# A change to a kernel

A Trainium2 kernel in raw Bass. Each change is traced through the code before it is run; then its result is given, and at the end why.

## The inputs

From the reference program:

~~~python
D_MODEL = 1024
BATCH = 1
SEQ = 256
DEPTH = 2
PLE_DIM = 256
N_MIXERS = 2
D_FF = 2816
FFN_HALF = 0.5
MLA_HEADS = 16
MLA_Q_RANK = 512
MLA_KV_RANK = 256
MLA_NOPE = 64
MLA_ROPE = 32
MLA_V = 64
ROPE_THETA = 10000.0
FOX_HEADS = 16
FOX_HEAD_DIM = 64
Q_BLOCK = 128
EPS = 1e-6
N_MLA_LAYERS = (DEPTH + N_MIXERS - 1) // N_MIXERS
N_FOX_LAYERS = DEPTH // N_MIXERS
DEPTH_2 = 1
BRANCH_W = D_MODEL // 2
POOL_WINDOWS = (2, 4, 8, 16)
N_POOL_GROUPS = len(POOL_WINDOWS)
POOL_GROUP_W = BRANCH_W // N_POOL_GROUPS
DILATED_GROUPS = ((128, 1), (512, 4), (2048, 16))
N_ATT_GROUPS = len(DILATED_GROUPS)
HEAD_DIM = 64
HEADS_PER_GROUP = BRANCH_W // HEAD_DIM
N_ATT_HEADS = N_ATT_GROUPS * HEADS_PER_GROUP
QKV_W = N_ATT_HEADS * HEAD_DIM
NUM_BUCKETS = 32
MAX_DISTANCE = 1024
IN_W = 2 * BRANCH_W + 3 * QKV_W + BRANCH_W + 2 * D_MODEL
RMS_EPS = 1e-6
NEG_INF = -1e30
_drawn_inputs = setup_inputs
def setup_inputs(seed=0):
    out = dict(first_inputs(seed))
    for name, value in second_inputs(seed + 1).items():
        if name != "x":
            out[name + "_2"] = value
    return out
def setup_inputs(seed=0):
    import zlib
    import numpy as np
    out = dict(_drawn_inputs(seed))
    spreads = {}
    factors = {'mla_g_q_lat': 3.292,
     'mla_g_qn': 3.404,
     'mla_g_kn': 3.43,
     'fox_g_qn': 3.068,
     'fox_g_kn': 2.706,
     'norm_gain_2': 3.971,
     'b_gate_2': 28.701,
     'rel_bias_2': 4.641,
     'pool_scale_2': 3.137}
    for name, (base, spread) in spreads.items():
        noise = np.random.default_rng([zlib.crc32(name.encode()), seed]).standard_normal(out[name].shape)
        drawn = base * np.exp(spread * noise) if base else spread * noise
        out[name] = __import__('jax').numpy.asarray(drawn.astype(out[name].dtype))
    for name, factor in factors.items():
        out[name] = (out[name] * factor).astype(out[name].dtype)
    return out
~~~

## The kernel

This version passes the check below. Parts that the changes do not touch are left out, as marked.

~~~python
from contextlib import ExitStack
import numpy as np
import concourse.bass as bass
from concourse import mybir
F32 = mybir.dt.float32
F32R = mybir.dt.float32r
BF16 = mybir.dt.bfloat16
I32 = mybir.dt.int32
ALU = mybir.AluOpType
ACT = mybir.ActivationFunctionType
AX = mybir.AxisListType.X
P = 128
S = 256
NT = S // P
D = 1024
DK = D // P
# ... lines 17 to 19 left out
H = 16
QR, KVR, ROPE, NOPE = 512, 256, 32, 64
DQ = NOPE + ROPE
# ... lines 23 to 27 left out
RING = 4
GC = 2048
# ... lines 30 to 49 left out
def plan():
    sizes = {
        "norm": (0, 0, (1, 1, 1, 1), (4, 4, 4, 4)),
# ... lines 53 to 59 stand in the diff
               tuple([n + 2 * (b == 3) for b, n in enumerate(U_FILLS)])),
    }
    order = [("n0", "norm"), ("f0", "ffn_t"), ("n1", "norm"), ("mla", "mla"), ("n2", "norm"),
             ("f1", "ffn_p"), ("n3", "norm"), ("p0", "ple"), ("n4", "norm"), ("f2", "ffn"), ("n5", "norm"),
# ... lines 64 to 75 left out
PLAN, NGROUPS = plan()
QUAD = 32
# ... lines 78 to 81 left out
def heads_at():
    before = {"mla": (1, 1, 1, 0), "fox": (0, 0, 0, 3), "b2": (0, 0, 0, 2)}
# ... lines 84 to 97 stand in the diff
FOX_BLOCKS = ((0, 0), (1, 1), (1, 0))
FOX_SPLITS = (8, 10, 12, 16)
# ... lines 100 to 103 left out
def build(nc, I, out):
    with ExitStack() as ctx:
        def sem(name):
            return ctx.enter_context(nc.semaphore(name))
# ... lines 108 to 115 left out
        wh = sb("wh", [P, RING, GC], F32R)
        wl = sb("wl", [P, RING, GC], F32R)
# ... lines 118 to 121 left out
        xl = sb("xl", [P, DK, S], F32R)
# ... lines 123 to 137 left out
        lrs = sb("lrs", [P, 2, NT])
# ... lines 139 to 150 left out
            def x(name, shape, dt=F32, offset=None):
                n = int(np.prod(shape[1:])) * (2 if dt == BF16 else 4)
                o = at[0] if offset is None else offset
                at[0] = max(at[0], o + (n + 31) // 32 * 32)
                return nc.alloc_sbuf_tensor_at(name, list(shape), dt, offset=XB + o)
# ... lines 156 to 168 left out
        qn = x("qn", [P, NT, H * DQ])
        kn = x("kn", [P, NT, H * DQ])
        vn = x("vn", [P, NT, H * HD])
        lat = x("lat", [P, NT, QR + KVR])
        o_l = NT * (H * DQ * 2 + H * HD + QR + KVR) * 4
        lh = x("lh", [P, 6, S], F32R)
        ll = x("ll", [P, 6, S], F32R)
        qkT = x("qkT", [P, 2, 2 * S], offset=o_l)
        probs = x("probs", [P, 2, 3 * P], offset=o_l + 4 * 1024)
        pT = x("pT", [P, 2, 3 * P], offset=o_l + 7 * 1024)
        sqb = x("sqb", [P, 2, H * DQ], offset=o_l + 12 * 1024)
        rt = x("rt", [P, 4, H, 16])
        kpe = x("kpe", [P, NT, ROPE])
        kpr = x("kpr", [P, NT, ROPE])
        x = region()
        x("below", [P, 1], offset=2 * (2 * FCH * S * 4) + 2 * NT * 256 * 4 + 2 * NT * 768 * 4 - 32)
# ... lines 185 to 187 left out
        tsb = x("tsb", [H8, TAB], offset=2 * (2 * FCH * S * 4) + 2 * NT * 256 * 4)
# ... lines 189 to 249 left out
        acc_t = ctx.enter_context(nc.psum_tensor("acc", [P, NT, 2, 512], F32))
        M = ctx.enter_context(nc.psum_tensor("misc", [P, 4, 512], F32))
        scratch = nc.dram_tensor("bias_by_offset", (H8, NRUN, RUN, 128), F32, kind="Internal")
        compact = nc.dram_tensor("bias_table", (H8, TAB), F32, kind="Internal")
        decay_d = nc.dram_tensor("decay_rows", (NT, H, P), F32, kind="Internal")
# ... lines 255 to 266 stand in the diff
        p_in = sem("p_in")
        raw_in = [sem(f"raw_in{i}") for i in range(RING)]
# ... lines 269 to 274 left out
        w_used = sem("w_used")
        acc_ready = sem("acc_ready")
        acc_read = [sem(f"acc_read{i}") for i in range(2)]
# ... lines 278 to 334 left out
        def acc_reads(q):
            return 2 * (q // 2) + 2
        def tile_ready(eng, q, t, g, i=0, di=0):
            if t == 0 or g is None:
                eng.wait_ge(acc_ready, q + 1 + di * i)
            else:
                eng.wait_ge(w_used, g + 1 + 2 * di * i)
# ... lines 342 to 362 left out
        def _(sp):
            def room(g, i=0):
                if g >= RING + 2:
                    sp.wait_ge(lo_done, g - RING - 1 + RING * i)
                elif g >= RING:
                    sp.wait_ge(piece_lo, 4 * (g - RING + 1))
            def fetch(g, parts, i=0):
                room(g, i)
                for dst, src in parts:
                    sp.dma_start(dst, src).then_inc(raw_in[g % RING], 16)
            def tall(g, w, row, col, n=512):
                dst = raw[:, g % RING, 0:4 * n].rearrange("p (k n) -> p k n", k=4)
                src = w[row:row + 512, col:col + n].rearrange("(k p) n -> p k n", p=P)
                fetch(g, [(dst[:, 2 * j:2 * j + 2, :], src[:, 2 * j:2 * j + 2, :]) for j in range(2)])
            def wide(g, w, row, col=0):
                dst = raw[:, g % RING, :].rearrange("p (k n) -> p k n", k=2)
                src = w[row:row + 256, col:col + D].rearrange("(k p) n -> p k n", p=P)
                fetch(g, [(dst[:, j:j + 1, :], src[:, j:j + 1, :]) for j in range(2)])
            def gate_up(g, w, k, c, i=0):
                dst = raw[:, g % RING, :].rearrange("p (k u n) -> p k u n", k=4, u=2)
# ... lines 383 to 428 left out
            for n, c in enumerate(FOX_CHUNKS):
                for k in range(2):
                    tall(g + fox_group(n) + k, I["fox_w_in"][0], 512 * k, 512 * c)
                if n == 0:
                    dst = raw[:, (g + 2) % RING, 0:DK * H].rearrange("p (k n) -> p k n", k=DK)
# ... lines 434 to 452 left out
        def rows_ready(eng, r, t):
            if r == 0:
                eng.wait_ge(x_in[t], 16)
# ... lines 456 to 462 stand in the diff
        def x_cols(x, r, k, t):
# ... lines 464 to 479 left out
        def _(pe):
# ... lines 481 to 484 left out
            def wait_group(g, i=0):
                pe.wait_ge(lo_done, g - 1 + RING * i)
            def open_acc(q, i=0):
                if q >= 2:
                    pe.wait_ge(acc_read[q % 2], acc_reads(q - 2) + 2 * i)
            def open_tile(q, t):
                if q >= 2:
                    pe.wait_ge(acc_read[q % 2], acc_reads(q - 2) - 1 + t)
# ... lines 493 to 495 left out
            def products(dst, hi, lo, rhs_h, rhs_l, first, last):
                pe.matmul(dst, hi, rhs_h, start=first, stop=False)
                pe.matmul(dst, hi, rhs_l, start=False, stop=False)
                return pe.matmul(dst, lo, rhs_h, start=False, stop=last)
            def tall_group(g, q, ah_, al_, k0, kts, n, first, last, x_wait=None):
# ... lines 501 to 512 left out
                mm.then_inc(w_used, 1)
            def wide_tile(g, q, t, ah_, al_, k0, first, last, between=None, x_wait=None):
# ... lines 515 to 532 left out
                if t == NT - 1:
                    mm.then_inc(w_used, 1)
            def wide_first(g, q, ah_, al_):
                s = g % RING
                for n in range(2):
                    for t in range(NT):
                        open_tile(q + n, t)
                        for k in range(2):
                            r = slice(k * D + n * 512, k * D + (n + 1) * 512)
                            cols = slice(t * P, (t + 1) * P)
                            mm = products(acc(q + n, t), ah_[:, k, cols], al_[:, k, cols], wh[:, s, r], wl[:, s, r],
                                          k == 0, False)
                mm.then_inc(w_used, 1)
# ... lines 546 to 592 left out
            def first_fill(name, r, g, q, n=512):
                ready = x_wait(name)
                for t in range(NT):
                    open_tile(q, t)
                    for k in range(DK):
# ... lines 598 to 611 left out
                        if t == NT - 1 and k % 4 == 3:
                            mm.then_inc(w_used, 1)
            def ffn(name, nname, r, after, r_after, with_p=None):
                g0, q0, f0, r0 = PLAN[name]
# ... lines 616 to 656 left out
            def heads(ready):
                base = HEADS["mla"][1]
                sq = PLAN["mla"][1] + S_FILL
                def turned(i):
                    ready(i)
                    tb, tn = i % 2, i // 2
                    open_m(tb, base[tb] + 2 * tn)
                    for t in range(NT):
                        turn(tb, slice(t * P, (t + 1) * P), qn[:, t, i * DQ:(i + 1) * DQ], DQ)
                    for t in range(NT):
                        mm = turn(tb, slice(S + t * P, S + (t + 1) * P), kn[:, t, i * DQ:(i + 1) * DQ], DQ)
                    mm.then_inc(m_ready[tb], 1)
                def scores(j, turn_first=None):
                    tb, tn = j % 2, j // 2
                    pe.wait_ge(m_read[tb], base[tb] + 2 * tn + 2)
                    s = j % 2
                    qT, kT = qkT[0:DQ, s, 0:S], qkT[0:DQ, s, S:2 * S]
                    open_acc(sq + j)
                    if j >= 5 and j % 2:
                        turn_first((j - 5) // 2)
                    sc = acc(sq + j, 1)
                    pe.matmul(sc[:, 0:P], qT[:, 0:P], kT[:, 0:P], start=True, stop=False)
                    pe.matmul(sc[:, 0:P], identb[:, :], causal[:, P:2 * P], start=False, stop=True)
                    pe.matmul(sc[:, P:3 * P], qT[:, P:S], kT, start=True, stop=False)
                    pe.matmul(sc[:, 2 * P:3 * P], identb[:, :], causal[:, P:2 * P],
                              start=False, stop=True).then_inc(acc_ready, 1)
                def probabilities(j):
                    pe.wait_ge(acc_read[(sq + j) % 2], acc_reads(sq + j))
                    open_m(2, base[2] + j)
                    for n in range(3):
                        mm = turn(2, slice(n * P, (n + 1) * P), probs[:, j % 2, n * P:(n + 1) * P])
                    mm.then_inc(m_ready[2], 1)
                def values(j):
# ... lines 690 to 692 left out
                    for t in range(NT):
                        for n, (col, kt) in enumerate(blocks[t]):
                            mm = pe.matmul(M[:, 3, t * HD:(t + 1) * HD], pT[:, j % 2, col * P:(col + 1) * P],
# ... lines 696 to 698 left out
                def step(i, turn_first, first_products):
# ... lines 700 to 704 left out
                        first_products((i - 7) // 2, (i - 7) % 2)
                    if 0 <= i - 2 < H:
# ... lines 707 to 721 stand in the diff
                    values(0)
                    turned(5)
                    probabilities(2)
                    values(1)
                    scores(4)
                    probabilities(3)
                    values(2)
                return begin, step
            def o_slot(k, n):
                g = PLAN["mla"][0] + 10 + k // 2
                return g % RING, slice((k % 2) * D + n * 512, (k % 2) * D + (n + 1) * 512)
            def o_weights(k, n):
                quarter = 2 * (k % 2) + n
                if k < 2 or quarter == 3:
                    wait_group(PLAN["mla"][0] + 10 + k // 2)
                else:
                    pe.wait_ge(quarter_lo, 3 * (k // 2 - 1) + quarter + 1)
            def turn_first(k):
                pe.wait_ge(m_read[3], HEADS["mla"][1][3] + 2 * k + 2)
                if k:
                    pe.wait_ge(first_lo, k)
                pe.transpose(acc(PLAN["mla"][1] + S_FILL + 2 * k + 5, 1)[:, 3 * P:4 * P], hn[:, 0, k * P:(k + 1) * P],
                             ident[:, :])
            def first_products(k, part):
                q = PLAN["mla"][1]
                hi, lo = xh[:, k, 0:P], xl[:, k, 0:P]
                if part == 0:
# ... lines 749 to 759 stand in the diff
                if part == 0:
                    return
                if k < DK - 1:
                    pe.wait_ge(first_lo, k + 1)
                else:
# ... lines 765 to 771 stand in the diff
                k = blocks[-1][1]
                pe.wait_ge(m_read[3], HEADS["mla"][1][3] + 2 * k + 2)
                open_m(b, OT_READS[b])
                for n, (t, k) in enumerate(blocks):
# ... lines 776 to 782 stand in the diff
                    pe.wait_ge(first_hi, k + 1)
                if k == 0:
                    pe.wait_ge(first_lo, 6)
                for n in range(2):
# ... lines 787 to 790 left out
                    pe.matmul(acc(fill + n, 1), xh[:, k, P:S], wh[:, s, w], start=k == 0, stop=False)
                    pe.matmul(acc(fill + n, 1), xh[:, k, P:S], wl[:, s, w], start=False, stop=False)
            def second_low(k):
                if k == 6:
                    pe.wait_ge(first_lo, 7)
                else:
                    b = 0 if k < 4 else 1 if k < 6 else 2
# ... lines 798 to 804 stand in the diff
            pe.wait_ge(ident_in, 16)
            rows_ready(pe, 0, 0)
            turn_rows("n0", 0)
            ffn("f0", "n0", 0, "n1", 1)
            g, q, f, r = PLAN["mla"]
            first_fill("n1", 1, g, q, LAT - QR)
            def turn_latents(ks, fill):
                pe.wait_ge(acc_read[fill % 2], acc_reads(fill))
# ... lines 813 to 831 left out
            def keys_values(c):
# ... lines 833 to 836 left out
                for n in range(2):
                    fill = q + MLA_KV_FILL[c] + n
                    open_acc(fill)
                    for t in range(NT):
                        for k in range(2):
                            w = slice(k * D + n * 512, k * D + (n + 1) * 512)
                            mm = products(acc(fill, t), lh[:, 4 + k, t * P:(t + 1) * P], ll[:, 4 + k, t * P:(t + 1) * P],
                                          wh[:, s, w], wl[:, s, w], k == 0, k == 1)
                        mm.then_inc(acc_ready if t == 0 else (kv_ready, w_used)[n], 1)
                    if c + n == 0:
# ... lines 847 to 853 stand in the diff
                               None if n else lambda t, k: pe.wait_ge(m_read[k // 2], r[k // 2] + 1))
            def mla_ready(i):
                if i % 8 == 0:
                    pe.wait_ge(q_rotated, i // 8 + 1)
# ... lines 858 to 865 stand in the diff
                    turn_behind(0, [(1, 0), (1, 1), (1, 2), (1, 3)])
            turn_behind(1, [(1, 4), (1, 5), (0, 6), (1, 6)])
# ... lines 868 to 886 left out
            def ple(name, nname, r, after, r_after):
# ... lines 888 to 899 left out
                wide_stage(g, q, xh, xl, DK, 0, gate_wait, None, True, 2)
# ... lines 901 to 903 left out
                for t in range(NT):
                    for n in range(2):
# ... lines 906 to 915 left out
                        mm.then_inc(acc_ready if t == 0 else (proj_ready, w_used)[n], 1)
# ... lines 917 to 920 left out
            def even(i):
                if i < PAIRS:
                    fill = q + fox_fill(1 if i < PAIRS // 2 else 4)
                    if i % (PAIRS // 2) == 0:
                        pe.wait_ge(acc_read[fill % 2], acc_reads(fill))
# ... lines 926 to 931 left out
                if 0 <= j < PAIRS:
                    fill = q + fox_fill(2 if j < PAIRS // 2 else 5)
                    if j % (PAIRS // 2) == 0:
                        pe.wait_ge(acc_read[fill % 2], acc_reads(fill))
# ... lines 936 to 985 left out
            for n in range(1, 6):
                fill = q + fox_fill(n)
                open_acc(fill)
                for k in range(2):
                    w = fox_group(n) + k
                    wait_group(g + w)
                    for half in range(2):
                        for j in range(2 * half, 2 * half + 2):
                            for t in range(NT):
                                cols, wc = slice(t * P, (t + 1) * P), slice(512 * j, 512 * j + 512)
# ... lines 996 to 1131 left out
            for c in range(len(B2_CHUNKS)):
# ... lines 1133 to 1138 left out
                for k in range(2):
# ... lines 1140 to 1144 left out
                    if w == 1:
# ... lines 1146 to 1148 left out
                        for n in range(NT):
                            dst = M[0:1, 3, n * P:(n + 1) * P].rearrange("p (a t j) -> p a t j", a=2, t=NT)
# ... lines 1151 to 1190 left out
            def half_tile(g0, fill, t, n, ah_, al_, kts, x_wait=None):
                for k in range(kts):
# ... lines 1193 to 1197 left out
                    cols = slice(t * P, (t + 1) * P)
# ... lines 1199 to 1230 left out
        def _(act):
# ... lines 1232 to 1272 left out
            def round_x(name, r, t, k):
# ... lines 1274 to 1280 left out
                act.activation(x_cols(xh, r, k, t), turned(r, k, t), ACT.Copy,
                               scale=gains[:, c:c + 1]).then_inc(xh_done, 1)
# ... lines 1283 to 1305 left out
            def ffn(name, r):
                g0, q0, f0, _ = PLAN[name]
                def silus(c, i=0):
                    q, g = q0 + c, g0 + 2 * c + 1
                    for t in range(NT):
# ... lines 1311 to 1313 left out
                        act.activation(sg[:, c % 2, t, :], acc(q, t)[:, 0:256], ACT.Silu,
                                       scale=rstd[:, t:t + 1]).then_inc(silu_done, 1)
                def round_a(c):
                    batch = [n for n, (a, b) in enumerate(BATCHES) if a <= c < b][0]
                    act.wait_ge(turned_done, len(BATCHES) * FIRST_SILU[name] + batch + 1)
                    act.activation(ah[:, 2 * c:2 * c + 2, :], aT[:, 2 * c:2 * c + 2, :], ACT.Copy).then_inc(ah_done, 1)
# ... lines 1320 to 1331 left out
                if name in ("f1", "f3"):
                    act.wait_ge(m_ready[2], f0[2] + 1)
# ... lines 1334 to 1351 left out
            def round_latents(ks):
                for k in ks:
                    act.wait_ge(m_ready[k // 2], f[k // 2] + 1)
                    c = G_QLAT + k
                    act.activation(lh[:, k, :], M[:, k // 2, (k % 2) * S:(k % 2 + 1) * S], ACT.Copy,
                                   scale=gains[:, c:c + 1]).then_inc(lh_done, 1)
# ... lines 1358 to 1371 left out
            def square_keys(c):
                act.wait_ge(table_out, 16)
                for t in range(NT):
                    for n in range(2):
                        fill = q + MLA_KV_FILL[c] + n
                        act.wait_ge(acc_read[fill % 2], acc_reads(fill))
                    act.activation(sqb[:, t, 1024 * c:1024 * c + 512].rearrange("p (h d) -> p h d", d=NOPE),
                                   kn4[:, t, 8 * c:8 * c + 8, 0:NOPE], ACT.Square).then_inc(heads_sq, 1)
# ... lines 1380 to 1388 stand in the diff
                fill = q + MLA_Q_FILL[n]
                tile_ready(act, fill, 0, g + MLA_Q[n])
                act.wait_ge(lat_rstd, 2 + 1)
                act.activation(qn[:, 0, 384 * n:384 * n + 384], acc(fill, 0)[:, 0:384], ACT.Copy,
                               scale=lrs[:, 0, 0:1]).then_inc(acc_read[fill % 2], 1)
# ... lines 1394 to 1398 left out
            queries(0)
            split_to(g + 9)
            queries(1)
# ... lines 1402 to 1405 left out
            keys_values(1, 1)
            split_to(g + 11)
# ... lines 1408 to 1414 stand in the diff
                def copy_queries(i):
                    tb, tn = i % 2, i // 2
                    act.wait_ge(m_ready[tb], f[tb] + tn + 1)
                    if i >= 2:
                        act.wait_ge(acc_ready, sq + i - 1)
                    act.activation(qkT[0:DQ, i % 2, 0:S], M[0:DQ, tb, 0:S], ACT.Copy,
                                   scale=headg[0:DQ, 0:1]).then_inc(m_read[tb], 1)
                def exponentials(j):
                    act.wait_ge(max_done, j + 1)
                    if j >= 2:
                        act.wait_ge(m_ready[2], f[2] + j - 1)
                    for t, (a, b) in enumerate(((0, P), (P, 3 * P))):
                        act.activation(probs[:, j % 2, a:b], acc(sq + j, 1)[:, a:b], ACT.Exp,
                                       bias=nmx[:, t, j:j + 1], scale=hrs[:, t, j:j + 1],
# ... lines 1429 to 1436 left out
                def begin():
                    for i in range(3):
# ... lines 1439 to 1444 stand in the diff
                    square_queries(1, 0)
                    copy_queries(5)
                    exponentials(3)
                    square_queries(1, 1)
                    split_half(0)
                    exponentials(4)
                    split_half(1)
                return begin, step
            def round_first(k):
                act.activation(xh[:, k, 0:P], acc(q + S_FILL + 2 * k + 5, 1)[:, 3 * P:4 * P], ACT.Copy)                   .then_inc(first_hi, 1)
            def round_behind(b):
                act.wait_ge(m_ready[b], OT_FILLS[b] + 1)
                if b == 0:
                    act.activation(xh[:, 0:4, P:S], M[:, 0, :].rearrange("p (k n) -> p k n", k=4), ACT.Copy)                       .then_inc(oh_done, 1)
                elif b == 1:
                    act.activation(xh[:, 6, :], M[:, 1, S:2 * S], ACT.Copy).then_inc(first_hi, 1)
                    act.activation(xh[:, 4:6, P:S], M[:, 1, 0:S].rearrange("p (k n) -> p k n", k=2), ACT.Copy)                       .then_inc(oh_done, 1)
                else:
                    act.activation(xh[:, 7, :], M[:, 2, 0:S], ACT.Copy).then_inc(first_hi, 1)
            begin, step = heads()
# ... lines 1465 to 1474 left out
            def ple(name, nname, r, after, r_after):
                g, q, _, _ = PLAN[name]
                def sigmoids(t):
                    for n in range(2):
                        tile_ready(act, q + n, t, g + 3)
                        act.activation(gate[:, t, 512 * n:512 * n + 512], acc(q + n, t), ACT.Sigmoid,
                                       scale=scaled(r, t)).then_inc(acc_read[(q + n) % 2], 1)
# ... lines 1482 to 1500 left out
            def even(i):
                if i < PAIRS:
                    act.wait_ge(m_ready[0], hf[0] + 2 * i + 1)
                    act.activation(qTf[:, :], M[:, 0, 0:S], ACT.Copy, scale=headg[:, 2:3]).then_inc(m_read[0], 1)
# ... lines 1505 to 1511 left out
                if 0 <= i - 2 < PAIRS:
                    j = i - 2
                    act.wait_ge(m_ready[2], hf[2] + 2 * j + 2)
                    act.activation(oh[:, j, :], M[:, 2, 0:S], ACT.Copy).then_inc(oh_done, 1)
            def odd(i):
                j = i - 1
                if 0 <= j < PAIRS:
                    act.wait_ge(m_ready[3], hf[3] + j + 1)
                    act.activation(pTf[:, 1, :], M[:, 3, 0:3 * P], ACT.Copy).then_inc(m_read[3], 1)
# ... lines 1521 to 1532 left out
            for n, c in enumerate(FOX_CHUNKS):
# ... lines 1534 to 1545 left out
                for t in range(NT):
# ... lines 1547 to 1549 left out
                    if c < 4:
# ... lines 1551 to 1553 left out
                        act.activation(sqf[:, m % 2, t, :], acc(fill, t), ACT.Square,
                                       scale=scaled(5, t)).then_inc(heads_sq, 1)
                    else:
                        act.activation(vf[:, t, 512 * (c - 4):512 * (c - 3)], acc(fill, t), ACT.Copy,
                                       scale=rstd[:, t:t + 1]).then_inc(acc_read[fill % 2], 1)
# ... lines 1559 to 1580 left out
            def odd(i):
                if i < NU:
                    grp, n = UNITS[i]
                    for lane in range(2):
                        act.wait_ge(max_done, H + 2 * i + lane + 1)
                        for m in range(2 if grp == 0 else 4):
                            if grp == 0:
                                t, head, cols = m, 2 * n + lane, slice(m * S, m * S + S)
                            else:
                                t, head, cols = m % 2, 4 * n + 2 * (m // 2) + lane, slice(m * P, m * P + P)
# ... lines 1591 to 1601 left out
            for c, (what, j) in enumerate(B2_CHUNKS):
# ... lines 1603 to 1648 left out
                if c == 12:
                    pf = q + B2_YAT
                    for k in range(4):
                        act.wait_ge(acc_ready, pf + 1)
                        act.activation(yah[:, k, :], acc(pf, k // 2)[:, (k % 2) * S:(k % 2 + 1) * S], ACT.Copy,
                                       scale=gains[:, G_POOL + k:G_POOL + k + 1]).then_inc(oh_done, 1)
# ... lines 1655 to 1663 left out
            for n in range(2):
                fill, cols = q + B2_OUT + n, slice(512 * n, 512 * n + 512)
# ... lines 1666 to 1673 left out
        def _(dve):
# ... lines 1675 to 1810 left out
            def ffn(name, r, after):
                g0, q0, f0, _ = PLAN[name]
# ... lines 1813 to 1825 left out
                def turned_blocks(n):
# ... lines 1827 to 1830 left out
                    for m in range(first, last):
                        i, o = m % 4, m // 4
                        src = a_n[QUAD * i:QUAD * i + QUAD, batch % 2, :, 0:256 * (b - a)]
                        dst = aT[QUAD * o:QUAD * o + QUAD, 2 * a:2 * b, :]
# ... lines 1835 to 1859 left out
                if name in ("f1", "f3"):
                    dve.wait_ge(ph_done, 1 if name == "f1" else 2)
# ... lines 1862 to 1919 left out
            def keys_values(c, n):
# ... lines 1921 to 1923 left out
                else:
                    dve.wait_ge(w_used, g + MLA_KV[c] + 1)
                dve.wait_ge(lat_rstd, 2)
                copy_kv(nc.vector, fill, 1, 2 * c + n)
            def queries(n):
                fill = q + MLA_Q_FILL[n]
                tile_ready(dve, fill, 1, g + MLA_Q[n])
                dve.wait_ge(lat_rstd, 2 + 2)
                dve.tensor_scalar(qn[:, 1, 384 * n:384 * n + 384], acc(fill, 1)[:, 0:384], lrs[:, 0, 1:2], None,
                                  ALU.mult).then_inc(acc_read[fill % 2], 1)
# ... lines 1934 to 1941 left out
            dve.wait_ge(acc_read[q % 2], acc_reads(q))
# ... lines 1943 to 1945 left out
            queries(1)
# ... lines 1947 to 1950 left out
            keys_values(1, 1)
            for t in range(NT):
# ... lines 1953 to 1959 stand in the diff
                def copy_keys(i):
                    tb, tn = i % 2, i // 2
                    dve.wait_ge(m_ready[tb], f[tb] + tn + 1)
                    if i >= 2:
                        dve.wait_ge(acc_ready, sq + i - 1)
                    dve.wait_ge(m_read[tb], r[tb] + 2 * tn + 1)
                    dve.tensor_scalar(qkT[0:DQ, i % 2, S:2 * S], M[0:DQ, tb, S:2 * S],
                                      headg[0:DQ, 1:2], None, ALU.mult).then_inc(m_read[tb], 1)
                def maxima(j):
                    dve.wait_ge(acc_ready, sq + j + 1)
                    sc = acc(sq + j, 1)
# ... lines 1971 to 1976 left out
                def copy_turned(j):
# ... lines 1978 to 1980 left out
                    dve.tensor_copy(pT[:, j % 2, :], M[:, 2, 0:3 * P]).then_inc(m_read[2], 1)
                    dve.wait_ge(acc_read[(sq + j) % 2], acc_reads(sq + j))
# ... lines 1983 to 1999 left out
                def begin():
                    copy_keys(0)
                    copy_keys(1)
                    sum_keys(1, 0)
                    maxima(0)
                    copy_keys(2)
                    maxima(1)
                    sum_keys(1, 1)
# ... lines 2008 to 2013 stand in the diff
                    outputs(0)
                    copy_keys(5)
                    copy_turned(2)
                    outputs(1)
                    maxima(4)
                    sum_queries(1, 0)
                    copy_turned(3)
                    outputs(2)
                    scale_keys(1, 0)
                return begin, step
# ... lines 2024 to 2027 left out
            def rest_behind(b):
                if b == 0:
                    dve.wait_ge(oh_done, OH["mla"] + 1)
                    dve.tensor_tensor(xl[:, 0:4, P:S], M[:, 0, :].rearrange("p (k n) -> p k n", k=4),
                                      xh[:, 0:4, P:S].bitcast(F32), ALU.subtract).then_inc(m_read[0], 1)
                elif b == 1:
                    dve.wait_ge(oh_done, OH["mla"] + 2)
                    dve.tensor_tensor(xl[:, 6, :], M[:, 1, S:2 * S], xh[:, 6, :].bitcast(F32), ALU.subtract)                       .then_inc(first_lo, 1)
                    dve.tensor_tensor(xl[:, 4:6, P:S], M[:, 1, 0:S].rearrange("p (k n) -> p k n", k=2),
                                      xh[:, 4:6, P:S].bitcast(F32), ALU.subtract).then_inc(m_read[1], 1)
                else:
                    dve.wait_ge(first_hi, DK)
                    dve.tensor_tensor(xl[:, 7, :], M[:, 2, 0:S], xh[:, 7, :].bitcast(F32), ALU.subtract)                       .then_inc(m_read[2], 1)
            def matrix_out(g, q, r, nname):
                split_to(g + 5)
                residual(q, g + 3, 1.0, 0)
                split_to(g + 6)
                rest(nname, r, 0)
                residual(q, g + 3, 1.0, 1)
                split_to(done[0] + 1)
                rest(nname, r, 1)
            begin, step = heads()
            begin()
            for i in range(6, H + 3):
# ... lines 2052 to 2056 left out
                elif i == 7:
                    sum_queries(1, 1)
                elif i >= 8:
                    split_quarter((i - 8) % 4)
                if i % 2 == 0 and i <= H:
                    rest_first(i // 2 - 3)
# ... lines 2063 to 2069 stand in the diff
                def embed(t, n, between=None):
                    fill = q + 2 + n
                    if t == 0:
                        dve.wait_ge(acc_ready, fill + 1)
                    elif n == 0:
                        dve.wait_ge(proj_ready, 1 if name == "p0" else 2)
                    else:
                        dve.wait_ge(w_used, g + 5)
                    dve.wait_ge(acc_read[(q + n) % 2], acc_reads(q + n))
                    cols = slice(512 * n, 512 * n + 512)
                    dve.tensor_tensor(gate[:, t, cols], acc(fill, t), gate[:, t, cols], ALU.mult)\
# ... lines 2081 to 2083 left out
                    dve.wait_ge(acc_read[fill % 2], acc_reads(fill) - 1 + t)
# ... lines 2085 to 2116 left out
            def scale_heads(m):
                n = m + m // 2
                fill = q + fox_fill(n)
                if n == 0:
                    dve.wait_ge(acc_read[fill % 2], acc_reads(fill))
# ... lines 2122 to 2309 left out
            for c, (what, j) in enumerate(B2_CHUNKS):
# ... lines 2311 to 2345 left out
                if c == 11:
                    pf = q + B2_MIX
                    for t in range(NT):
                        tile_ready(dve, pf, t, None)
                        dve.wait_ge(acc_read[(q + B2_FILL[10]) % 2], acc_reads(q + B2_FILL[10]))
# ... lines 2351 to 2372 left out
            for t in range(NT):
                for n in range(2):
                    fill = q + B2_PB + n
                    tile_ready(dve, fill, t, g + 35)
                    cols = slice(512 * n, 512 * n + 512)
                    dve.tensor_tensor(orev[:, n, :], acc(fill, t), gts[:, t, D + 512 * n:D + 512 * n + 512],
                                      ALU.mult).then_inc(acc_read[fill % 2], 1)
                    dve.wait_ge(acc_read[fill % 2], acc_reads(fill) - 1 + t)
# ... lines 2381 to 2396 left out
            for n, cols in enumerate(halves):
                if n == 0:
                    dve.wait_ge(out_half, 1)
                else:
                    dve.wait_ge(w_used, g + 40)
                dve.tensor_tensor(h[:, 1, cols], acc(q + B2_OUT + n, 1), h[:, 1, cols], ALU.add)\
                   .then_inc(acc_read[(q + B2_OUT + n) % 2], 1)
                if n == 0:
                    dve.wait_ge(sq_half, 1)
                    dve.tensor_tensor(hn[:, 1, cols], h[:, 1, cols], fg[:, cols], ALU.mult).then_inc(early_y, 1)
# ... lines 2407 to 2409 left out
        def _(pool):
# ... lines 2411 to 2415 left out
            def inverse_rms(dst, src, n, width, signal):
                link(pool.tensor_scalar(dst, src, 1.0 / width, EPS, ALU.mult, ALU.add))
                pool.tensor_tensor(dst, dst, mhalf[:, 0:n], ALU.pow).then_inc(signal, 1)
# ... lines 2419 to 2437 left out
            for n, (c, width) in enumerate(((1, KVR), (0, QR))):
                for t in range(NT):
                    pool.wait_ge(lat_sq, 2 * t + 2 if n == 0 else 2 * NT + t + 1)
                    inverse_rms(lrs[:, c, t:t + 1], lss[:, c, t:t + 1], 1, width, lat_rstd)
            for c in range(2):
                for t in range(NT):
# ... lines 2444 to 2452 stand in the diff
                    pool.wait_ge(heads_sq, 2 * NT * c + NT + t + 1)
                    m4 = [rt[:, 2 * t + m // 2, 8 * (m % 2):8 * (m % 2) + 8, :] for m in range(4)]
                    for m, (x, j) in enumerate(((x1, 0), (x2, 1), (x1, 2), (x2, 3))):
                        e = pool.tensor_tensor(m4[m], x, tb[j], ALU.mult)
# ... lines 2457 to 2464 left out
                for a, b in ((8 * c, 8 * c + 2), (8 * c + 2, 8 * c + 8)):
                    dst, half = hrs[:, 0:NT, a:b], mhalf[:, 0:NT * (b - a)].rearrange("p (t n) -> p t n", t=NT)
                    link(pool.tensor_scalar(dst, hss[:, 0:NT, a:b], 1.0 / DQ, EPS, ALU.mult, ALU.add))
                    pool.tensor_tensor(dst, dst, half, ALU.pow).then_inc(heads_rstd, 1)
            pool.wait_ge(m_ready[3], PLAN["n2"][2][3])
# ... lines 2470 to 2547 left out
def constants():
# ... lines 2549 to 2566 left out
    for g, w in enumerate(POOL_WINDOWS):
        for t in range(S):
            lo, hi = max(t - w // 2, 0), min(t + w // 2 - 1, S - 1)
# ... lines 2570 to 2594 left out
    feed, I = {}, {}
    for name, a in arrays.items():
        feed[f"in_{name}_dram"] = a
        I[name] = nc.dram_tensor(f"in_{name}_dram", a.shape, mybir.dt.from_np(a.dtype), kind="ExternalInput").ap()
# ... lines 2599 to 2602 left out
~~~

## The check

Each version is built for the chip and then run in the instruction-level simulator with its race detector on. The run must end, and the outputs must be finite and agree with the reference within bounds. A version can fail by a data race, a semaphore race, a deadlock, NaN or inf, wrong values, a read of memory that it has not written, or a refusal by the build. The simulator fills memory that was never written with NaN and refuses most reads of bytes that still belong to an earlier tile.

## Change 1, to the kernel above

~~~diff
--- before.py
+++ after.py
@@ -53,7 +53,7 @@
         "ffn": (33, 13, (0, 0, 0, 0), (0, 0, 0, 0)),
         "ffn_t": (33, 13, (0, 0, 0, G3), (0, 0, 0, G3)),
         "ffn_p": (33, 13, (0, 0, 1, 0), (0, 0, 1, 0)),
-        "mla": (14, 12 + H, (H // 2 + 2, H // 2 + 2, H + 2, H), (H + 2, H + 2, H + 2, H)),
+        "mla": (14, 11 + H, (H // 2 + 2, H // 2 + 2, H + 2, H), (H + 2, H + 2, H + 2, H)),
         "fox": (17, 9, (H, H, H, H // 2 + 3), (H, H, H, H // 2 + 3)),
         "ple": (5, 4, (0, 0, 0, 0), (0, 0, 0, 0)),
         "b2": (40, 26, tuple([n + 2 * (b == 3) for b, n in enumerate(U_FILLS)]),
@@ -84,14 +84,14 @@
     return {n: tuple([a + b for a, b in zip(PLAN[n][x], before[n])] for x in (2, 3)) for n in before}
 HEADS = heads_at()
 TABLE_AT = (2, 4, 6)
-S_FILL = 10
+S_FILL = 9
 OT_READS = tuple(HEADS["mla"][1][b] + H for b in range(4))
 OT_FILLS = tuple(HEADS["mla"][0][b] + (H // 2, H // 2, H, H)[b] for b in range(4))
 SHARE_FILLS = (2, 2, 1, 1)
 B2_END = tuple(HEADS["b2"][1][b] + U_FILLS[b] + SHARE_FILLS[b] for b in range(4))
 PAIRS = H // 2
 MLA_KV, MLA_Q = (4, 7), (5, 6, 8, 9)
-MLA_KV_FILL, MLA_Q_FILL = (2, 6), (4, 5, 8, 9)
+MLA_KV_FILL, MLA_Q_FILL = (2, 6), (4, 5, 8)
 FOX_CHUNKS = [0, 2, 4, 1, 3, 5]
 FOX_AT = {(7, 0): 0, (8, 0): 1, (8, 1): 2, (10, 0): 3, (10, 1): 4, (12, 0): 5, (12, 1): 6}
 FOX_REST = 7
@@ -255,12 +255,16 @@
         h_d = nc.dram_tensor("h_by_token", (S, D), F32, kind="Internal")
         def acc(q, t):
             return acc_t[:, t, q % 2, :]
+        def last_q(t):
+            return acc(PLAN["mla"][1] + 7 + t, 0)[:, 0:4 * DQ]
         x_in = [sem(f"x_in{t}") for t in range(NT)]
         ident_in = sem("ident_in")
         gains_in = sem("gains_in")
         small_in = sem("small_in")
         ph_done = sem("ph_done")
         oh_done = sem("oh_done")
+        last_q_ready = sem("last_q_ready")
+        last_q_read = sem("last_q_read")
         first_hi = sem("first_hi")
         first_lo = sem("first_lo")
         quarter_lo = sem("quarter_lo")
@@ -456,7 +460,7 @@
             elif r in (4, 8):
                 eng.wait_ge(h_added, NT * (r // 4 - 1) + t + 1)
             else:
-                q = {1: PLAN["f0"][1] + 12, 2: PLAN["mla"][1] + 11 + H, 3: PLAN["f1"][1] + 12,
+                q = {1: PLAN["f0"][1] + 12, 2: PLAN["mla"][1] + 10 + H, 3: PLAN["f1"][1] + 12,
                      5: PLAN["f2"][1] + 12, 6: PLAN["fox"][1] + 8, 7: PLAN["f3"][1] + 12,
                      9: PLAN["b2"][1] + B2_OUT + 1}[r]
                 eng.wait_ge(acc_read[q % 2], acc_reads(q) - 1 + t)
@@ -707,15 +711,18 @@
                         probabilities(i - 2)
                     if 0 <= i - 3 < H:
                         values(i - 3)
-                def begin():
+                def begin(last_queries):
                     turned(0)
                     turned(1)
+                    last_queries(range(3, 5))
                     scores(0)
                     turned(2)
                     scores(1)
                     turned(3)
+                    last_queries(range(5, 7))
                     scores(2)
                     probabilities(0)
+                    last_queries(range(7, 8))
                     turned(4)
                     scores(3)
                     probabilities(1)
@@ -749,11 +756,11 @@
                     pe.wait_ge(first_hi, k + 1)
                 for n in range(2):
                     s, w = o_slot(k, n)
-                    dst = acc(q + 10 + H + n, 0)
+                    dst = acc(q + 9 + H + n, 0)
                     if part == 0:
                         o_weights(k, n)
                         if k == 0:
-                            pe.wait_ge(acc_read[(q + 8 + n) % 2], acc_reads(q + 8 + n))
+                            pe.wait_ge(last_q_read, NT)
                         pe.matmul(dst, hi, wh[:, s, w], start=k == 0, stop=False)
                     if part == n:
                         pe.matmul(dst, hi, wl[:, s, w], start=False, stop=False)
@@ -765,7 +772,7 @@
                     pe.wait_ge(m_read[2], OT_READS[2] + 1)
                 for n in range(2):
                     s, w = o_slot(k, n)
-                    mm = pe.matmul(acc(q + 10 + H + n, 0), lo, wh[:, s, w], start=False, stop=k == DK - 1)
+                    mm = pe.matmul(acc(q + 9 + H + n, 0), lo, wh[:, s, w], start=False, stop=k == DK - 1)
                     if k == DK - 1:
                         mm.then_inc(acc_ready, 1)
             def turn_behind(b, blocks):
@@ -776,7 +783,7 @@
                     mm = turn(b, slice(n * P, n * P + P), hn[:, t, k * P:(k + 1) * P])
                 mm.then_inc(m_ready[b], 1)
             def second_high(k):
-                fill = PLAN["mla"][1] + 10 + H
+                fill = PLAN["mla"][1] + 9 + H
                 if k < 6:
                     pe.wait_ge(oh_done, OH["mla"] + k // 4 + 1)
                 else:
@@ -798,7 +805,7 @@
                     pe.wait_ge(m_read[b], OT_READS[b] + 1)
                 for n in range(2):
                     s, w = o_slot(k, n)
-                    mm = pe.matmul(acc(PLAN["mla"][1] + 10 + H + n, 1), xl[:, k, P:S], wh[:, s, w],
+                    mm = pe.matmul(acc(PLAN["mla"][1] + 9 + H + n, 1), xl[:, k, P:S], wh[:, s, w],
                                    start=False, stop=k == DK - 1)
                 if k % 2:
                     mm.then_inc(w_used, 1)
@@ -847,7 +854,7 @@
                         turn_latents(range(4), q + 1)
             for c in range(2):
                 keys_values(c)
-                for n in (2 * c, 2 * c + 1):
+                for n in (2 * c, 2 * c + 1)[0:2 - c]:
                     open_acc(q + MLA_Q_FILL[n])
                     wait_group(g + MLA_Q[n])
                     tall_group(g + MLA_Q[n], q + MLA_Q_FILL[n], lh, ll, 0, 4, 4 * DQ, True, True,
@@ -858,8 +865,25 @@
                     pe.wait_ge(heads_ready, NT * (i // 8 + 1))
                     fill = q + MLA_KV_FILL[i // 8] + 1
                     pe.wait_ge(acc_read[fill % 2], acc_reads(fill))
+            def last_queries(units):
+                w = g + MLA_Q[3]
+                for u in units:
+                    t, k = u // 4, u % 4
+                    if u == 0:
+                        wait_group(w)
+                    if k == 0:
+                        fill = q + 7 + t
+                        pe.wait_ge(acc_read[fill % 2], acc_reads(fill))
+                    cols = slice(384 * k, 384 * k + 384)
+                    mm = products(last_q(t), lh[:, k, t * P:(t + 1) * P], ll[:, k, t * P:(t + 1) * P],
+                                  wh[:, w % RING, cols], wl[:, w % RING, cols], k == 0, k == 3)
+                    if u == 3:
+                        mm.then_inc(last_q_ready, 1)
+                    elif u == 7:
+                        mm.then_inc(w_used, 1)
             begin, step = heads(mla_ready)
-            begin()
+            last_queries(range(3))
+            begin(last_queries)
             for i in range(6, H + 2):
                 step(i, turn_first, first_products)
                 if i == H:
@@ -1380,9 +1404,11 @@
             def square_queries(c, t):
                 w = slice(768 * c, 768 * c + 768)
                 q = PLAN["mla"][1]
-                for n in (2 * c, 2 * c + 1):
+                for n in (2 * c, 2 * c + 1)[0:2 - c]:
                     fill = q + MLA_Q_FILL[n]
                     act.wait_ge(acc_read[fill % 2], acc_reads(fill))
+                if c:
+                    act.wait_ge(last_q_read, NT)
                 act.wait_ge(heads_ss, 2 * NT * c + NT)
                 act.activation(sqb[:, t, w], qn[:, t, w], ACT.Square).then_inc(heads_sq, 1)
             def queries(n):
@@ -1408,7 +1434,9 @@
             queries(2)
             square_keys(1)
             act.activation(rs[:, 0, 0:1], gains[:, 0:1], ACT.Exp)
-            queries(3)
+            def last_queries():
+                act.wait_ge(last_q_ready, 1)
+                act.activation(qn[:, 0, 1152:1536], last_q(0), ACT.Copy, scale=lrs[:, 0, 0:1]).then_inc(last_q_read, 1)
             def heads():
                 f, _ = HEADS["mla"]
                 sq = PLAN["mla"][1] + S_FILL
@@ -1439,6 +1467,7 @@
                         copy_queries(i)
                     exponentials(0)
                     copy_queries(3)
+                    last_queries()
                     exponentials(1)
                     copy_queries(4)
                     exponentials(2)
@@ -1953,7 +1982,10 @@
                 scale_keys(0, t)
             queries(2)
             split_to(g + 11)
-            queries(3)
+            def last_queries():
+                dve.wait_ge(w_used, g + MLA_Q[3] + 1)
+                dve.tensor_scalar(qn[:, 1, 1152:1536], last_q(1), lrs[:, 0, 1:2], None, ALU.mult)\
+                   .then_inc(last_q_read, 1)
             def heads():
                 f, r = HEADS["mla"]
                 sq = PLAN["mla"][1] + S_FILL
@@ -2008,6 +2040,7 @@
                     copy_keys(3)
                     maxima(2)
                     copy_turned(0)
+                    last_queries()
                     copy_keys(4)
                     maxima(3)
                     copy_turned(1)
@@ -2063,7 +2096,7 @@
             rest_behind(1)
             split_quarter(3)
             rest_behind(2)
-            matrix_out(g + 10, q + 10 + H, 2, "n2")
+            matrix_out(g + 10, q + 9 + H, 2, "n2")
             ffn("f1", 2, "n3")
             def ple(name, nname, r, after):
                 g, q, _, _ = PLAN[name]
@@ -2444,9 +2477,11 @@
                     pool.wait_ge(heads_ss, 2 * NT * c + t + 1)
                     inverse_rms(hrs[:, 2 + t, 8 * c:8 * c + 8], hss[:, 2 + t, 8 * c:8 * c + 8], 8, DQ, heads_rstd)
                 for t in range(NT):
-                    for n in (2 * c, 2 * c + 1):
+                    for n in (2 * c, 2 * c + 1)[0:2 - c]:
                         fill = PLAN["mla"][1] + MLA_Q_FILL[n]
                         pool.wait_ge(acc_read[fill % 2], acc_reads(fill))
+                    if c:
+                        pool.wait_ge(last_q_read, NT)
                     qv = qn[:, t, :].rearrange("p (h d) -> p h d", d=DQ)[:, 8 * c:8 * c + 8]
                     tb = [tab[:, 0, t, j, :].unsqueeze(1).to_broadcast([P, 8, 16]) for j in range(4)]
                     x1, x2 = qv[:, :, NOPE:NOPE + 16], qv[:, :, NOPE + 16:DQ]
~~~

### Trace

1. Hunks in order.
   - `plan`: the mla fill count goes from 12 + H to 11 + H.
   - `S_FILL` goes from 10 to 9. `MLA_Q_FILL` loses its fourth entry.
   - New `last_q(t)` = `acc(PLAN["mla"][1] + 7 + t, 0)[:, 0:384]`, PSUM. New semaphores `last_q_ready` and `last_q_read`.
   - `rows_ready`: r = 2 moves to fill 10 + H.
   - PE `begin(last_queries)`: units 3-4, 5-6 and 7 are placed among turns and scores.
   - `first_products` and the second-half products: output fills move to 9 + H + n; the opening wait becomes `last_q_read >= NT`.
   - PE query loop: chunk 3 is dropped; PE `last_queries` is added.
   - ACT `square_queries`, `queries(3)` and `begin`; DVE likewise; `matrix_out` moves to 9 + H; Pool rotation waits.

2. Fill accounting, with q the mla base. Old fills: 0 and 1 latents, 2-3 keys/values 0, 4-5 queries 0 and 1, 6-7 keys/values 1, 8-9 queries 2 and 3, 10..25 scores, 26-27 output; total 28 = 12 + H. New fills: 8 is queries 2, 9..24 scores, 25-26 output; total 27 = 11 + H. `9 + H + n` gives 25 and 26, and `rows_ready` uses 10 + H = 26, the last one. These agree.

3. Does the parity of later stages matter? The base of every later stage drops by one. `acc` takes q % 2, and `acc_reads(q) = 2 * (q // 2) + 2` counts two increments per fill of that parity. All printed later uses are relative to q (`acc_read[(q + n) % 2]`, `acc_reads(q + n)`). Stages before mla: f0 has 13 fills, and norm 0. With mla base = 13 if only f0 precedes it, the base is odd. The later base was 41 and becomes 40. In ple, `acc_read[(q + n) % 2]` stands beside fill q + 2 + n, the same parity by construction. In b2 and fox the fills come through `fox_fill` and `B2_FILL`. Nothing printed fixes an absolute parity.

4. Accumulator banks. `acc(q, t)` picks bank (t, q % 2), so four banks. `last_q(0)` is bank (t 0, parity of q+7); `last_q(1)` is bank (t 0, parity of q+8). Both are the t = 0 banks, of fills 7 and 8. Scores use `acc(sq + j, 1)`, the t = 1 banks, so the two sets are disjoint. Who else uses the t = 0 banks during heads? `turn_first(k)` transposes into `acc(PLAN["mla"][1] + S_FILL + 2 * k + 5, 1)[:, 3 * P:4 * P]`, t = 1. `first_products` uses t = 0 from `acc(q + 25 + n, 0)`, gated by `last_q_read >= 2`. Fill 25 has the parity of 7 + even, so the same bank as `last_q(0)`; fill 26 that of `last_q(1)`. Both reads are complete at `last_q_read >= 2`.

5. Is the write by `last_queries` after the previous reads? At k == 0, fill = q + 7 + t waits `acc_read[fill % 2] >= acc_reads(fill)`. Every earlier fill of that parity has both reads counted then. For t = 0, fill 7 is the second half of keys_values(1), read by ACT and DVE. For t = 1, fill 8 is queries 2. Score fills 9 and 10 are later of the same parity: could scores' increments meet that wait early? Scores for fill 9 begin after `last_queries(range(3, 5))`, whose unit 4 holds the t = 1 wait on fill 8. Fill 9 has the parity of 7, waited on at unit 0. Fill 10's `scores(1)` comes after the unit 4 wait. Neither wait can be filled by later increments.

6. `open_acc(sq + j)`: scores(0), fill 9, waits `acc_reads(7)`; scores(1), fill 10, waits `acc_reads(8)`. Each fill needs two increments. Score fills give two, evidently as before (lines left out). Fill 8 gives ACT `queries(2)` and DVE `queries(2)`, two. With the base odd, fill 7 is even in absolute terms; counts follow fill number alone and stay consecutive.

7. Output fills: `first_products` at fill 25 formerly waited on `acc_read` of fill q + 8. Does the t = 1 half at fill 25 still get ordered? `second_high` runs after the heads' scores, and its opening lines 787-790 are left out, relative to `fill`. Reading `acc_ready`: fills 0..24 give one each, with 25 and 26 from `mm.then_inc(acc_ready, 1)`. Chunk 3 formerly gave one `acc_ready` through `tall_group`; it now gives `last_q_ready` instead, in line with one fill fewer. Score waits `acc_ready >= sq + j + 1` therefore match.

8. `w_used` counts per group. `wait_group(w)` for w = g + 9, increment at u == 7. Group 9 is the last before group 10 (o weights), so the order of `w_used` increments stays 8, 9, 10. DVE waits `w_used >= g + 9 + 1`, the same as the old `tile_ready` value. The increment now comes mid-`begin`, after scores(2) and probabilities(0).

9. Does the later release of slot 9 % RING close a cycle? Slot (g + 9) % 4 is refilled by group g + 13. ACT and DVE run `split_to(g + 11)` before `heads`, and the remaining split work, groups 12 and 13, as `split_half` and `split_quarter`. In ACT, `split_half(0)` stands after `square_queries(1, 1)`, itself after `last_q_read >= 2`; group 12 lands on slot 8, already free after queries 2. DVE's `split_quarter` begins at i >= 8. `turned(5)` and `values(1)` follow unit 7 on PE. No printed line before unit 7 needs group 13.

10. Deadlock test over the begins. PE: units 0-2 | turned 0, 1 | units 3-4 | scores 0 | turned 2 | scores 1 | turned 3 | units 5-6 | scores 2 | probabilities 0 | unit 7 | turned 4. ACT: copies 0-2, exp 0, copy 3, `last_queries` (unit 3, already issued), exp 1, copy 4. copy 2 needs `acc_ready` through scores 0 and turned 2, both before. DVE: copies 0, 1, maxima 0, copy 2, maxima 1, copy 3, maxima 2 (scores 2), copy_turned 0 (probabilities 0), `last_queries` (unit 7), copy 4 (turned 4). probabilities(0) waits reads of score 0, both from exp 0; the `acc_read` wait inside `copy_turned` stays after exp. scores(2) fill 11 needs `acc_reads(9)`: exp 0. No cycle. DVE `sum_keys(1, 1)` precedes; it needs ACT `square_keys(1)`, done before.

11. Pool rotation for c = 1 waits `last_q_read`, then `heads_sq`; does Pool's query rotation for c = 1, needed by heads 8 on, wait behind? `mla_ready(8)` is in step 8 or so, after `begin`. ACT `square_queries(1, 0)` waits `heads_ss`, from `sum_keys`, earlier in DVE. No cycle.

12. Memory hazards for the operands. `lh` and `ll` are read by PE until unit 7. Their regions: `qkT` lies at `o_l`, the same offset as the first tensor after `lat`. Is `lh` at `o_l`? `x` places `lh` at `at[0]`, and the sum of qn, kn, vn and lat is NT*(2*H*DQ + H*HD + QR + KVR)*4, exactly `o_l`. So `lh` occupies `o_l` .. + 6*256*4 = 6144 bytes, and `ll` 6144 .. 12288. `qkT` occupies [0, 2*512*4 = 4096), `probs` 4096 .. 7168, `pT` 7168 .. 10240, `sqb` from 12288.

13. Who writes those bytes before unit 7? ACT `copy_queries(0)` writes `qkT[0:DQ, 0, 0:S]`, bytes 0..1024 of `lh`, which is `lh[:, 0, :]`; DVE `copy_keys(0)` writes 1024..2048, `lh[:, 1, :]`. On PE, copy 0 waits only for `m_ready[0]` from turned(0), after units 0-2. Unit 3 reads `lh[:, 3]` (3072..4096), unit 4 `lh[:, 0]` with t = 1, columns 128..256, bytes 512..1024. Unit 4 is issued after turned(1), with no wait on it by copy 0.

14. Could `qkT` have a different dtype or place? Its declaration `x("qkT", [P, 2, 2 * S], offset=o_l)` is printed, F32 by default, and it is unchanged; `alloc_sbuf_tensor_at` uses XB + o. The region name `x` is one region, so XB is shared. Unit 4 reads `lh[0:128, 0, 128:256]` while copy 0 writes partitions 0..95 of those bytes. `copy_queries(0)` has i < 2, so it skips the `acc_ready` wait.

15. Likewise unit 5 reads `lh[:, 1, 128:256]`, where `copy_keys(0)` wrote; units 6 and 7 read k = 2, 3, where copies for head 1 write 2048..4096. scores(0) and scores(1) even wait for copies 0 and 1 before units 5-7 are issued, so these read q/k values instead of latents. `ll[:, 0..]` at 6144 on meets `probs` slot 0/1 (4096..7168): slot 1 is 5632..7168, and exp 1 follows scores 1; `ll[:, 1]` is 7168..8192, inside `pT`, written later by copy_turned 0, possibly before unit 7 reads `ll[:, 3]` at 9216..10240 in pT slot 1.

16. Is the overlap real in size? At `lh`: [P, 6, S] F32R takes 2*... `x` uses 4 bytes for non-BF16, 6*256*4 = 6144. `o_l` uses HD and H as in `vn`. The line after `lat` sets `o_l` and next allocates `lh` without offset, so `at[0]` equals `o_l`, provided the region starts at 0 and the lines before it belong to an earlier region. Sizes are multiples of 32, so no rounding. The `qn` allocation follows lines left out, but `o_l` names the sum from `qn` on, which fits a fresh region.

17. Weighing. Fill counts, banks, semaphores and wait cycles close. The fault is SBUF reuse: PE reads of `lh` in units 4 to 7 are unordered with, or after, writes to `qkT` by ACT and DVE. Unit 4 against `copy_queries(0)` has no ordering semaphore, so the race detector is expected to object first; the overwritten latents would also give wrong queries for heads 12 to 15 in the second token tile.

Verdict before the run: it fails with a data race (chance of passing: 6 in 100).

### Result

The version failed with a data race.

~~~text
RaceCondition: Single-core race (core 0)
WRITE(qkT_96) without proper synchronization with prior op READ(lh_94) which is PE instruction #1086, but this WRITE is only synchronized with PE instructions through #1078.
Prior Instruction I-1811 :  PE Matmult wait:S[acc_read1]>=22 out=[dt.float32@acc_set+512:[[2048, 128], [1, 384]]] in=[dt.float32r@wh_50_set+4096:[[8192, 128], [1, 384]], dt.float32r@lh_94_set+128:[[1536, 128], [1, 128]]] start_tensor_calc=True stop_tensor_calc=False tile_size=(128, 128) tile_position=(0, 0) 
Current Instruction I-6851 : ACT Activation wait:S[m_ready0]>=4 out=[dt.float32@qkT_96_set:[[1024, 96], [1, 256]]] in=[dt.float32@misc_set:[[2048, 96], [1, 256]], 0, dt.float32@headg_63_set:[[4, 96], [1, 1]], 0] func=ActivationFunctionType.Copy  update:S[m_read0]++1
  F
~~~

## Trying a fix

Steps 13 and 14 found it: the prior PE Matmult I-1811, reading lh_94+128, is unit 4, and the current ACT Activation I-6851, writing qkT_96, is copy_queries(0). Step 15 adds probs and pT over later reads, so all three need bytes outside lh and ll.

~~~diff
--- before.py
+++ after.py
@@ -174,11 +174,11 @@
         lh = x("lh", [P, 6, S], F32R)
         ll = x("ll", [P, 6, S], F32R)
-        qkT = x("qkT", [P, 2, 2 * S], offset=o_l)
-        probs = x("probs", [P, 2, 3 * P], offset=o_l + 4 * 1024)
-        pT = x("pT", [P, 2, 3 * P], offset=o_l + 7 * 1024)
         sqb = x("sqb", [P, 2, H * DQ], offset=o_l + 12 * 1024)
         rt = x("rt", [P, 4, H, 16])
         kpe = x("kpe", [P, NT, ROPE])
         kpr = x("kpr", [P, NT, ROPE])
+        qkT = x("qkT", [P, 2, 2 * S])
+        probs = x("probs", [P, 2, 3 * P])
+        pT = x("pT", [P, 2, 3 * P])
         x = region()
         x("below", [P, 1], offset=2 * (2 * FCH * S * 4) + 2 * NT * 256 * 4 + 2 * NT * 768 * 4 - 32)
~~~

The three tensors now follow kpr, apart from lh and ll, so units 3 to 7 keep their latents while the interleaving stays. They end at 78336 bytes, below the 106464 where "below" starts, so space should suffice. The new bytes likely belong to feed-forward tensors before and after, ordered through PE. Hidden faults in left-out waits, or in slot reuse and output opening, remain the main risk. Chance of passing: 80 in 100.

The patched version was refused by the build.

~~~text
AssertionError: SBUF tensor pT_102 at offset=228736 size=3072 overflows SBUF (231808 > 229376)
  line 2635, in kernel: build(nc, I, out)
  line 182, in build: pT = x("pT", [P, 2, 3 * P])
  line 155, in x: return nc.alloc_sbuf_tensor_at(name, list(shape), dt, offset=XB + o)
~~~

### A second try, on top of the first

The cause of the first try stands, but its patch fell short: no run took place. pT_102 at 228736 plus 3072 bytes gives 231808, 2432 past 229376; the first try put 10240 fresh bytes behind kpr and misjudged the room. A repair can reuse dead bytes of this stage. lat fills the 6144 bytes before o_l and is likely last read before lh and ll are complete, so it holds probs and pT, 3072 bytes each. The last units read only k 0 to 3. After keys_values(1), lh[:, 4:6] at 4096 to 6144 and ll[:, 4:6] at 10240 to 12288 past o_l are free. Each holds one 2048-byte qkT slot; the slots lie 6144 bytes, or 1536 elements, apart.

~~~diff
--- before.py
+++ after.py
@@ -174,11 +174,11 @@
         lh = x("lh", [P, 6, S], F32R)
         ll = x("ll", [P, 6, S], F32R)
+        qkT = x("qkT", [P, 2, 6 * S], offset=o_l + 4 * 1024)
+        probs = x("probs", [P, 2, 3 * P], offset=o_l - 6 * 1024)
+        pT = x("pT", [P, 2, 3 * P], offset=o_l - 3 * 1024)
         sqb = x("sqb", [P, 2, H * DQ], offset=o_l + 12 * 1024)
         rt = x("rt", [P, 4, H, 16])
         kpe = x("kpe", [P, NT, ROPE])
         kpr = x("kpr", [P, NT, ROPE])
-        qkT = x("qkT", [P, 2, 2 * S])
-        probs = x("probs", [P, 2, 3 * P])
-        pT = x("pT", [P, 2, 3 * P])
         x = region()
         x("below", [P, 1], offset=2 * (2 * FCH * S * 4) + 2 * NT * 256 * 4 + 2 * NT * 768 * 4 - 32)
~~~

No new space is taken: the declared qkT ends at 16384 past o_l, below the end of sqb, and printed code touches only its first 512 elements per slot, which miss sqb. rt, kpe and kpr keep their old places. Units 3 to 7 keep their latents. The risks are a late reader of lat, a left-out access to whole qkT slots, or a second fault in the new counts and bank waits. Chance of passing: 84 in 100.

The patched version passed the check.

The run confirms that moving `qkT` off the latent planes that are still read cures the race; it was not run on a chip. The code that last reads `lat` is left out, so only the passing run shows that its bytes are free for `probs` and `pT`. The interleaving and every wait stay. Given up: `qkT`, now declared `[P, 2, 6 * S]`, spans live `ll` planes and the start of `sqb`. "all three need bytes outside lh and ll": only `qkT` had to leave planes 0 to 3, and planes 4 and 5 served. The first try's "Step 15 adds probs and pT over later reads" is false: the moved reads under `probs` and under slot 0 of `pT` are issued before the PE increments that its writers wait for, and slot 1 of `pT` is first written after unit 7. In the last patch `probs` had to leave its old place only because `qkT` takes 4096 to 6144 past `o_l`; `pT` could have stayed. "below the 106464 where "below" starts": that guessed the left-out `FCH`; SBUF ends earlier.

## Why change 1 failed

The Trainium skill's TensorE page says matmuls start and complete in program order. Before the change the last query products preceded `turned(0)`, so that turn's increment covered their reads; an increment covers nothing issued after it.

A chip would be harmed: `scores(1)` waits for both copies of head 1 before unit 6 reads plane 2, so latents are overwritten on any schedule (not run).

The trace in hindsight. Steps 12 to 14 decided it.

Step 15 is partly false: "written later by copy_turned 0, possibly before unit 7 reads `ll[:, 3]`". `copy_turned(0)` writes slot 0, 7168..8704; unit 7 reads within 9216..10240, slot 1, which `copy_turned(1)` writes after DVE's `last_queries` has waited for unit 7.

Step 13 missed an earlier pair: unit 3 reads plane 3, which `copy_keys(1)` writes with no PE wait beyond `turned(1)`. So step 17's "units 4 to 7" should be units 3 to 7. The patched version moves that write too.

Steps 7, 9, 10 and 16 lean partly on left-out lines. Step 9 is also wrong that only groups 12 and 13 remain: `o_weights` waits on `quarter_lo` from k = 2 on, which is group 11, so that group too is split inside the heads; the step's conclusion about group 13 is not changed by this. The result settles step 16's doubt about the overlap, and 22 = `acc_reads(21)` confirms the base of 13 in step 3.

To carry over. When reads are moved later on an engine, past an increment that other engines wait on, compare the byte ranges they read with every later write to those bytes, under the same name or through a tensor placed over them at an explicit `offset`, and check that the writers' waits cover the moved reads.
